# A change to a kernel

A Trainium2 kernel in Tile. Each change is traced through the code before it is run; then its result is given, and at the end why.

## The inputs

From the reference program:

~~~python
D_MODEL = 1024
BATCH = 1
SEQ = 512
DEPTH = 2
N_MIXERS = 2
RMS_EPS = 1e-6
GM_CHUNK = 128
GM_WIDTH = 2 * D_MODEL
GM_GROUPS = 8
GM_GROUP_DIM = GM_WIDTH // GM_GROUPS
RET_QK_DIM = 256
RET_HEADS = D_MODEL // RET_QK_DIM
RET_V_DIM = 2 * D_MODEL // RET_HEADS
RET_CHUNK = 128
ROPE_BASE = 10000.0
D_FF = 4 * D_MODEL
N_A = (DEPTH + 1) // 2
N_B = DEPTH // 2
kernel_name = "hybrid_gmlp_retention_trunk"
_drawn_inputs = setup_inputs
def setup_inputs(seed: int = 0) -> dict:
    key = jax.random.key(seed)
    ks = jax.random.split(key, 16)
    f32 = jnp.float32
    nrm = lambda k, shape, scale: jax.random.normal(k, shape, f32) * scale
    return {
        "x": nrm(ks[0], (BATCH, SEQ, D_MODEL), 1.0),
        "norm_mix_g": 1.0 + nrm(ks[1], (DEPTH, D_MODEL), 0.02),
        "norm_ffn_g": 1.0 + nrm(ks[2], (DEPTH, D_MODEL), 0.02),
        "a_w_in": nrm(ks[3], (N_A, D_MODEL, 2 * GM_WIDTH), D_MODEL ** -0.5),
        "a_b_in": nrm(ks[4], (N_A, 2 * GM_WIDTH), 0.02),
        "a_v_norm_g": 1.0 + nrm(ks[5], (N_A, GM_WIDTH), 0.02),
        "a_w_s": nrm(ks[6], (N_A, GM_GROUPS, GM_CHUNK, GM_CHUNK), GM_CHUNK ** -0.5),
        "a_b_s": 1.0 + nrm(ks[7], (N_A, GM_GROUPS, GM_CHUNK), 0.02),
        "a_w_out": nrm(ks[8], (N_A, GM_WIDTH, D_MODEL), GM_WIDTH ** -0.5),
        "b_w_in": nrm(ks[9], (N_B, D_MODEL, 2 * RET_HEADS * (RET_QK_DIM + RET_V_DIM)), D_MODEL ** -0.5),
        "b_head_norm_g": 1.0 + nrm(ks[10], (N_B, RET_HEADS * RET_V_DIM), 0.02),
        "b_w_out": nrm(ks[11], (N_B, RET_HEADS * RET_V_DIM, D_MODEL), (RET_HEADS * RET_V_DIM) ** -0.5),
        "mlp_w1": nrm(ks[12], (DEPTH, D_MODEL, D_FF), D_MODEL ** -0.5),
        "mlp_w2": nrm(ks[13], (DEPTH, D_FF, D_MODEL), D_FF ** -0.5),
        "final_norm_g": 1.0 + nrm(ks[14], (D_MODEL,), 0.02),
    }
def setup_inputs(seed=0):
    import zlib
    import numpy as np
    out = dict(_drawn_inputs(seed))
    spreads = {}
    factors = {'a_b_in': 2.947,
     'a_v_norm_g': 16.573,
     'a_b_s': 18.127,
     'b_head_norm_g': 147.601,
     'final_norm_g': 23.462,
     'norm_ffn_g': 4.578}
    for name, (base, spread) in spreads.items():
        noise = np.random.default_rng([zlib.crc32(name.encode()), seed]).standard_normal(out[name].shape)
        drawn = base * np.exp(spread * noise) if base else spread * noise
        out[name] = __import__('jax').numpy.asarray(drawn.astype(out[name].dtype))
    for name, factor in factors.items():
        out[name] = (out[name] * factor).astype(out[name].dtype)
    return out
~~~

## The kernel

This version passes the check below. Parts that the changes do not touch are left out, as marked.

~~~python
from contextlib import ExitStack
import numpy as np
import concourse.bass as bass
import concourse.tile as tile
from concourse import mybir
from concourse.masks import make_identity
from concourse._compat import with_exitstack
F32 = mybir.dt.float32
F32R = mybir.dt.float32r
I32 = mybir.dt.int32
AF = mybir.ActivationFunctionType
ALU = mybir.AluOpType
PSUM = bass.MemoryType.PSUM
P = 128
T = 512
D = 1024
KD = D // P
NT = T // P
FF = 4096
GW = 2048
H = 4
DK = 256
DV = 512
EPS = 1e-6
class Raw:
    def __init__(self, src, parts=1, adds=(), over=None):
        self.src, self.parts, self.tile, self.done = src, parts, None, 0
        self.adds, self.over, self.next, self.slot, self.split, self.uses = adds, over, None, None, 0, 0
        self.extra = True
        self.after = 0
        if over is not None:
            over.next = self
    def free(self):
        return self.split >= self.uses and (self.next is None or self.next.free())
class Piece:
    def __init__(self, raw, view, shape, raws=(), make=None, over=None):
        self.raws, self.view, self.shape = [raw, *raws], view, shape
        self.make, self.over = make, over
        self.src = self.hi = self.lo = None
def pieces_f(w, rows, cols):
    out = []
    for c in range(cols[0], cols[1], 256):
        raw = Raw(w[rows[0] : rows[1], c : c + 256].rearrange("(k p) n -> p k n", p=P))
        for i in range(2):
            out.append(Piece(raw, (slice(None), slice(None), slice(i * P, (i + 1) * P)), [P, 8, P]))
    return out
def pieces_t(w, rows, cols, parts=1):
    out = []
    for r in range(rows[0], rows[1], 512):
        raw = Raw(w[r : r + 512, cols[0] : cols[1]].rearrange("(k p) n -> p k n", p=P), parts)
        for i in range(2):
            out.append(Piece(raw, (slice(None), slice(2 * i, 2 * i + 2), slice(None)), [P, 2, 512]))
    return out
def pieces_o(w, rows, cols):
    out = []
    for c in range(cols[0], cols[1], 512):
        raw = Raw(w[rows[0] : rows[1], c : c + 512].rearrange("(k p) n -> p k n", p=P))
        for i in range(2):
            out.append(Piece(raw, (slice(None), slice(None), slice(i * 256, (i + 1) * 256)), [P, 4, 256]))
    return out
@with_exitstack
def trunk(ctx, tc, x, norm_mix_g, norm_ffn_g, a_w_in, a_b_in, a_v_norm_g, a_w_s, a_b_s, a_w_out,
# ... lines 63 to 65 left out
    keep = ctx.enter_context(tc.tile_pool(name="keep", bufs=1))
    wts = ctx.enter_context(tc.tile_pool(name="wts", bufs=3))
    bigp = ctx.enter_context(tc.tile_pool(name="bigp", bufs=17))
    work = ctx.enter_context(tc.tile_pool(name="work", bufs=2))
    psum = ctx.enter_context(tc.tile_pool(name="psum", bufs=6, space=PSUM))
    dram = ctx.enter_context(tc.tile_pool(name="dram", bufs=1, space=bass.MemoryType.DRAM))
    LOOK = 3
    extra = []
    def big(shape, dt, name):
        return bigp.tile(shape, dt, tag="big", name=name)
    def tmp(name, tag, bufs=2):
        return work.tile([P, T], F32, tag=tag, name=name, bufs=bufs)
    def zt(name):
        return tmp(name, "z", 4)
    def acc(name):
        return psum.tile([P, 512], F32, tag="acc", name=name, bufs=6)
    def mis(name):
        return psum.tile([P, 512], F32, tag="mis", name=name, bufs=2)
    def f32(ap):
        return ap.bitcast(F32)
    ident = keep.tile([P, P], F32, name="ident")
    onesr = keep.tile([P, P], F32R, name="onesr")
    rows = keep.tile([P, P], F32, name="rows")
    rows2 = keep.tile([16, P], F32, name="rows2")
    gT = keep.tile([P, 80], F32, name="gT")
    wide = keep.tile([P, D], F32, name="wide")
    rbc, r2bc = wide[:, 0:T], wide[:, T:D]
    r4 = keep.tile([P, NT], F32, name="r4")
    ssqv = keep.tile([P, NT, 4], F32, name="ssqv")
    rs4 = keep.tile([P, NT], F32, name="rs4")
    ssf = keep.tile([P, NT, 2], F32, name="ssf")
    ms0 = keep.tile([P, NT], F32, name="ms0")
    mhalf = keep.tile([P, 2 * NT], F32, name="mhalf")
    mone = keep.tile([P, NT], F32, name="mone")
    r2s = keep.tile([P, 2, NT], F32, name="r2s")
    ssh = keep.tile([P, H, NT], F32, name="ssh")
    msh = keep.tile([P, H, NT], F32, name="msh")
    rh = keep.tile([P, H, NT], F32, name="rh")
    ea = keep.tile([P, NT], F32, name="ea")
    keep.tile([P, 276], F32, name="fill")
    tok = [big([P, NT, 512], F32, f"tok{c}") for c in range(2)]
    hH, hL, hF = [None] * KD, [None] * KD, [None] * KD
# ... lines 108 to 122 left out
    MIX, FFN, VG, HG, BU = 0, 16, 32, 48, 64
    order, steps, raws, pending = [], [], [], []
    may, hold = {"extra": True}, []
    pos = {"raw": 0, "piece": 0, "low": 0, "done": 0}
    def load_part(r):
        s = r.src.shape[1] // r.parts
        i = r.done
        nc.sync.dma_start(out=r.tile[:, i * s : (i + 1) * s, :], in_=r.src[:, i * s : (i + 1) * s, :])
        r.done += 1
    def place(r):
        a, shape, name = raws.index(r), [P] + list(r.src.shape[1:]), f"raw{raws.index(r)}"
        if r.next is not None:
            return big(shape, F32, name)
        used = [x.slot for x in raws[:a] if x.slot is not None and not x.free()]
        if used.count("own") < 2:
            r.slot = "own"
            return wts.tile(shape, F32, tag="raw", name=name, bufs=2)
        for i, t in enumerate(extra if r.extra else ()):
            if i not in used:
                r.slot = i
                return t.rearrange("p (a b) -> p a b", a=shape[1])
        return None
    def load_raws():
        while pos["raw"] < len(raws):
            r = raws[pos["raw"]]
            if pos["done"] < r.after:
                return
            if r.over is not None:
                if r.over.split < r.over.uses:
                    return
                r.tile, r.done = r.over.tile, r.parts
            elif r.tile is None:
                t = place(r)
                if t is None:
                    return
                r.tile = t
            while r.done < r.parts:
                load_part(r)
            if hold is not None:
                hold.append(r)
            else:
                add_up(r)
            pos["raw"] += 1
    def add_up(r):
        for src in r.adds:
            nc.gpsimd.dma_start(out=r.tile, in_=src, accum_op=ALU.add)
    def release():
        nonlocal hold
        held, hold = hold, None
        for r in held:
            add_up(r)
    def prep_tiles(i):
        p = order[i]
        p.hi = wts.tile(p.shape, F32R, tag="wH", name=f"wH{i}", bufs=4)
        p.lo = wts.tile(p.shape, F32R, tag="wL", name=f"wL{i}", bufs=3)
# ... lines 178 to 192 left out
    def lower(low):
        while pos["low"] < min(low, len(order)):
            p = order[pos["low"]]
            nc.vector.tensor_sub(out=p.lo, in0=p.src, in1=f32(p.hi))
            for r in p.raws:
                r.split += 1
            pos["low"] += 1
            load_raws()
    def launch(g):
        if next(g, "end") != "end":
            pending.append(g)
    def advance():
        for g in list(pending):
            if next(g, "end") == "end":
                pending.remove(g)
    def flush():
        while pending:
            advance()
    def refill():
        n = pos["done"]
        prep(n + (LOOK if n >= 4 else 1), n + (LOOK - 1 if n >= 4 else 1))
    def step(fn, *ps):
        for p in ps:
            order.append(p)
            for r in p.raws:
                if r not in raws:
                    r.extra = may["extra"]
                    raws.append(r)
            for r in p.raws:
                r.uses += 1
        steps.append((fn, ps))
    def do(fn):
        step(lambda: fn())
    def mm3(ps, ah, al, bh, bl, start, stop, resumed=False):
        for i, (a, b) in enumerate(((ah, bh), (ah, bl), (al, bh))):
            nc.tensor.matmul(ps, lhsT=a, rhs=b, start=start and i == 0, stop=stop and i == 2, skip_group_check=resumed)
    state = {}
    ready = set()
    of = [None, None]
    def fresh_h(k, gcol, full=False):
        b = k // 4
        if of[b] != gcol:
            of[b] = gcol
            if b == 0:
                hH[4:] = hL[4:] = [None] * 4
            for h, n in ((hH, "hH"), (hL, "hL")):
                t = big([P, 4, T], F32R, f"{n}{4 * b}")
                h[4 * b : 4 * b + 4] = [t[:, i, :] for i in range(4)]
            if full:
                t = whole[b] = big([P, 4, T], F32, f"hF{4 * b}")
                hF[4 * b : 4 * b + 4] = [t[:, i, :] for i in range(4)]
    def turn(ps, k, ns=range(NT)):
        for n in ns:
            nc.tensor.transpose(ps[:, n * P : (n + 1) * P], tok[k // 4][:, n, (k % 4) * P : (k % 4 + 1) * P], ident)
    def chunk(k, ps, gcol):
        fresh_h(k, gcol)
        g = gT[:, gcol + k : gcol + k + 1]
        nc.scalar.activation(hH[k], ps, AF.Copy, scale=g)
        nc.vector.scalar_tensor_tensor(out=hL[k], in0=ps, scalar=g, in1=f32(hH[k]), op0=ALU.mult, op1=ALU.subtract)
    def turned_chunk(k, gcol, bank=mis):
        ps = bank(f"ht{k}")
        turn(ps, k)
        chunk(k, ps, gcol)
    def add_parts(b):
        whole[b] = big([P, 4, T], F32, f"hF{4 * b}")
        for i in range(4):
            nc.vector.tensor_add(out=whole[b][:, i, :], in0=f32(hH[4 * b + i]), in1=f32(hL[4 * b + i]))
    def tsq(n, c):
        nc.scalar.activation(tmp(f"tsq{n}{c}", "sq"), tok[c][:, n, :], AF.Square, accum_out=ssf[:, n, c : c + 1])
    def rsqrt(dst, a, n):
        nc.gpsimd.tensor_tensor(out=dst, in0=a, in1=mhalf[:, 0:n], op=ALU.pow)
    def over_tokens(v):
        return v.unsqueeze(2).broadcast_to([P, NT, P])
    def by_token(v):
        return v.rearrange("p (n j) -> p n j", j=P)
    diag_mask = ident.unsqueeze(1).broadcast_to([P, NT, P])
    def split(src, name, low=nc.vector):
        tag = "uz" if src.shape[1] == T else "small"
        hi, lo = [work.tile(list(src.shape), F32R, tag=tag, name=f"{name}_{i}", bufs=2) for i in range(2)]
        nc.scalar.copy(out=hi, in_=src)
        low.tensor_tensor(out=lo, in0=src, in1=f32(hi), op=ALU.subtract)
        return hi, lo
    def sum_squares():
        a = work.tile([P, NT], F32, tag="ms", name="ms", bufs=2)
        nc.vector.tensor_tensor(out=a, in0=ssf[:, :, 0], in1=ssf[:, :, 1], op=ALU.add)
        nc.vector.tensor_scalar(out=a, in0=a, scalar1=1.0 / D, scalar2=EPS, op0=ALU.mult, op1=ALU.add)
        return a
    def root(dst, power):
        a = sum_squares()
        nc.gpsimd.tensor_tensor(out=dst, in0=a, in1=power[:, 0:NT], op=ALU.pow)
    def spread(src, dst, name):
        d = []
        for part in split(src, f"sp_{name}"):
            dg = work.tile([P, T], F32R, tag="uz", name=f"dg{len(d)}_{name}", bufs=2)
            nc.vector.tensor_tensor(out=by_token(dg), in0=diag_mask, in1=over_tokens(f32(part)), op=ALU.mult)
            d.append(dg)
        yield
        ps = mis(f"bc_{name}")
        nc.tensor.matmul(ps, lhsT=onesr, rhs=d[0], start=True, stop=False)
        nc.tensor.matmul(ps, lhsT=onesr, rhs=d[1], start=False, stop=True)
        nc.scalar.copy(out=dst, in_=ps)
    def norm(name):
        root(r4, mhalf)
        yield
        yield from spread(r4, rbc, name)
    def norm_squares():
        root(r2s[:, 0, :], mone)
        nc.vector.tensor_scalar(out=r2s[:, 1, :], in0=r2s[:, 0, :], scalar1=-1.0, scalar2=0.0, op0=ALU.mult, op1=ALU.add)
    def mm_f(p, ps, bH, bL, ks, last):
        for k in ks:
            mm3(ps, p.hi[:, k, :], p.lo[:, k, :], bH[k], bL[k], k == 0, k == last)
    def mm_o(p, t, ps, bH, bL):
        ts = slice(t * P, (t + 1) * P)
        for k in range(4):
            mm3(ps, p.hi[:, k, ts], p.lo[:, k, ts], bH[:, k, :], bL[:, k, :], k == 0, k == 3)
    def feat(p, bufs, evac, name, behind=None, bank=acc, first=False):
        def run(p):
            ps = bank(name)
            mm_f(p, ps, *bufs(), range(8), 7)
            advance()
            refill()
            if first:
                launch(evac(ps))
            if behind:
                behind()
            if not first:
                launch(evac(ps))
        step(run, p)
    def feat_late(p, q, bufs, evacs, name, between=None, behind=None):
        def run(p, q):
            pa, pb = acc(f"{name}a"), acc(f"{name}b")
            flush()
            for i, (r, ps, ks) in enumerate(((p, pa, range(4)), (q, pb, range(4)), (p, pa, range(4, 8)), (q, pb, range(4, 8)))):
                mm_f(r, ps, *bufs(), ks, 7)
                if i == 0 and between:
                    between()
            advance()
            refill()
            if behind:
                behind()
            launch(evacs[0](pa))
            launch(evacs[1](pb))
        step(run, p, q)
    def tokens(plist, bufs, evac, name, behind=None, last=None, banks=(acc,) * 4):
        accs = {}
        behind = behind or {}
        def one(i):
            def run(p):
                if i == 0:
                    for n in range(NT):
                        accs[n] = banks[n](f"{name}_{n}")
                aH, aL = bufs()
                for n in range(NT):
                    s = slice(n * P, (n + 1) * P)
                    for k in range(2):
                        kk = 2 * i + k
                        mm3(accs[n], aH[kk][:, s], aL[kk][:, s], p.hi[:, k, :], p.lo[:, k, :], kk == 0, kk == 7)
                advance()
                refill()
                if i in behind:
                    behind[i]()
                if i == 3:
                    for n in range(NT):
                        launch(evac(n, accs[n]))
            return run
        for i, p in enumerate(plist[:2] if last else plist):
            step(one(i), p)
        if last:
            step(lambda *ps: last(bufs, accs, evac, *ps), *plist[2:])
    def hs():
        return hH, hL
    def seven(w, row, col, a, dst, name, plan=range(7), behind={}, after={}, last=None, apart=False, scaled=False, swap=False, new=False, auto=True, middle=None, deep=1):
        def part(i, j, b):
            r, c = row + 512 * (deep * i + b), col + 512 * (1 - j if swap else j)
            return w[r : r + 512, c : c + 512].rearrange("(k p) n -> p k n", p=P)
        t1, pl = [], [[] for _ in range(7)]
# ... lines 369 to 375 left out
        t1 = t1[0] if deep == 1 else t1
        parts, banks, top = {}, {}, 4 * deep - 1
        BANK = "acbacda" if apart else "acbacaa"
        FIRST = (0, 1, 2, 5) if apart else (0, 1, 2)
        OUT = [[((0, 0), ALU.add)], [((1, 1), ALU.add)], [((0, 0), ALU.add)], [((0, 1), ALU.subtract)], [((0, 1), ALU.add)],
# ... lines 381 to 385 left out
        due = [q for outs in OUT for q, _ in outs]
        def add_to(m, n, t, op, bank):
            m, n = 2 * m + t, 1 - n if swap else n
            v, sign = dst[n][:, m, :], op == ALU.subtract
            if (m // 2, n) in fresh:
                nc.scalar.activation(v, bank, AF.Copy, scale=-1.0 if sign else 1.0)
            elif scaled:
                nc.vector.scalar_tensor_tensor(out=v, in0=bank, scalar=r2s[:, int(sign), m : m + 1], in1=v, op0=ALU.mult, op1=ALU.add)
            else:
                nc.vector.tensor_tensor(out=v, in0=v, in1=bank, op=op)
        def one(s, i, hook=None):
            then = dict(zip(plan, plan[1:])).get(s) if auto else None
            def run(p):
                bk = BANK[s]
                form(s)
                if i == 0 and s in FIRST:
                    banks[bk] = [acc(f"sm{name}{bk}{t}") for t in range(2)]
                for t in range(2):
                    for k in range(2):
                        kk = 2 * i + k
                        mm3(banks[bk][t], *parts[s](kk, t), p.hi[:, k, :], p.lo[:, k, :], s in FIRST and kk == 0, kk == top, True)
                advance()
                refill()
                if i == 0 and then is not None:
                    form(then)
                if (s, i) in behind:
                    behind[s, i]()
                if hook:
                    hook()
                if 2 * i + 1 == top:
                    for (m, n), op in OUT[s]:
                        for t in range(2):
                            add_to(m, n, t, op, banks[bk][t])
                        due.remove((m, n))
                        if (m, n) not in due:
                            ready.add(("unit", name, m, 1 - n if swap else n))
                        fresh.discard((m, 1 - n if swap else n))
                    if s in after:
                        after[s]()
            return run
        def ending(p, q, hook=None):
            (m, n), op = OUT[plan[-1]][0]
            form(plan[-1])
            for t in range(2):
                bk = banks[BANK[plan[-1]]][t]
                for kk in range(top - 3, top + 1):
                    r = (p, q)[kk // 2 % 2]
                    mm3(bk, *parts[plan[-1]](kk, t), r.hi[:, kk % 2, :], r.lo[:, kk % 2, :], False, kk == top, True)
                if middle:
                    if t == 0:
                        prep(pos["done"] + 2, pos["done"] + 1)
                    middle(t)
                add_to(m, n, t, op, bk)
                last(t)
                if t == 0 and hook:
                    hook()
        def form(s):
            if s not in parts:
                parts[s] = a(s)
        if not auto:
            regs = [lambda hook, s=s, i=i: step(one(s, i, hook), pl[s][i]) for s in plan for i in range(2 * deep)]
            if last:
                regs[-2:] = [lambda hook: step(lambda p, q: ending(p, q, hook), *pl[plan[-1]][-2:])]
            return t1, form, regs
        turns = [lambda s=s: [step(one(s, i), pl[s][i]) for i in range(2)] for s in plan]
        if last:
            turns[-1] = lambda: step(ending, *pl[plan[-1]])
        return t1, form, turns
    lo_t, hi_t = slice(0, T // 2), slice(T // 2, T)
    def half(v):
        return v.rearrange("p (k t) -> p k t", t=T // 2)
    def side_split(sp):
        return lambda k, t: tuple(sp[:, j, k, t * P : (t + 1) * P] for j in range(2))
    def side_acts(src2, name, direct=None, own=False):
        sums = {}
        def block(h, ts, c):
            return src2(h)[:, 2 * c : 2 * c + 2, ts]
        def room(kind, c):
            if not own:
                return half(tmp(f"s{kind}{name}{c}", "uz" if kind == "a" else "sq"))
            if "all" not in sums:
                sums["all"] = big([P, 4, T], F32, f"sa{name}")
            return half(sums["all"][:, c if kind == "a" else 2 + c, :])
        def src(s, c):
            if s in (0, 2, 6):
                return block(*((0, lo_t), None, (1, lo_t), None, None, None, (1, hi_t))[s], c)
            if s == 1:
                sums["s", c] = room("a", c)
                nc.vector.tensor_sub(out=sums["s", c], in0=block(0, hi_t, c), in1=block(1, hi_t, c))
            elif s == 3:
                assert (name, 1) in made
                nc.vector.tensor_sub(out=sums["s", c], in0=sums["s", c], in1=block(0, lo_t, c))
            elif s == 4:
                assert (name, 3) in made
                nc.vector.tensor_add(out=sums["s", c], in0=sums["s", c], in1=block(1, lo_t, c))
            else:
                sums["d", c] = room("d", c)
                nc.vector.tensor_sub(out=sums["d", c], in0=block(0, lo_t, c), in1=block(0, hi_t, c))
                return sums["d", c]
            return sums["s", c]
        def make(s):
            if direct and s in (0, 2, 6):
                return direct(s)
            sp = big([P, 2, 4, T // 2], F32R, f"sp{name}{s}")
            vs = []
            for c in range(2):
                vs.append(src(s, c))
                nc.scalar.copy(out=sp[:, 0, 2 * c : 2 * c + 2, :], in_=vs[c])
            for c in range(2):
                hi, lo = (sp[:, j, 2 * c : 2 * c + 2, :] for j in range(2))
                nc.vector.tensor_sub(out=lo, in0=vs[c], in1=f32(hi))
            made[name, s] = sp
            return side_split(sp)
        return make
    made = {}
    def direct_h(s):
        k0, t0 = {0: (0, 0), 2: (4, 0), 6: (4, 2)}[s]
        return lambda k, t: tuple(v[k0 + k][:, (t0 + t) * P : (t0 + t + 1) * P] for v in (hH, hL))
    def side_h(name):
        return side_acts(lambda h: whole[h], name, direct_h, True)
    def side_a(b, name):
        return side_acts(lambda h: aF[b + h], name)
    class Lazy(dict):
        def __init__(self, name):
            self.name = name
        def __missing__(self, n):
            self[n] = big([P, NT, DV], F32, f"{self.name}{n}")
            return self[n]
    win = a_w_in[0]
    vA, vB = Lazy("v0"), Lazy("v2")
    gu, bx = {}, {}
    def v_raw(j):
        return (vA, vB)[j // 2][j % 2]
    xb = x.rearrange("o (n p) d -> p (o n) d", p=P)
    def load_x(b, h=None):
        s = slice(0, 256) if h is None else slice(h * P, (h + 1) * P)
        nc.sync.dma_start(out=tok[b // 2][:, :, 256 * (b % 2) + s.start : 256 * (b % 2) + s.stop], in_=xb[:, :, b * 256 + s.start : b * 256 + s.stop])
    def load_bias(j):
        assert j != 3 or {("e", 0, n) for n in range(NT)} <= ready
        t = bx[j] = r2bc if j in (0, 3) else tmp(f"bv{j}", "uz")
        nc.sync.dma_start(out=t, in_=a_b_in[0, GW + 512 * j : GW + 512 * (j + 1)].partition_broadcast(P))
    def load_ws():
        bx["ws"] = big([P, 2, 8, P], F32, "ws")
        nc.sync.dma_start(out=bx["ws"][:, 0], in_=a_w_s[0].rearrange("g t s -> t g s"))
    def columns(src, lo, hi):
        n = hi - lo
        ps = mis(f"g_t{lo}")
        nc.tensor.transpose(ps[:, 0:n], src[0:n, :], ident[0:n, 0:n])
        nc.vector.tensor_copy(gT[:, lo:hi], ps[:, 0:n])
# ... lines 535 to 549 left out
    def ws_prep():
        w = bx["ws"]
        for i in range(2):
            ps = mis(f"wst{i}")
            for g in range(4):
                nc.tensor.transpose(ps[:, g * P : (g + 1) * P], w[:, 0, 4 * i + g, :], ident)
            nc.scalar.copy(out=w[:, 1, 4 * i : 4 * i + 4, :], in_=ps.rearrange("p (g t) -> p g t", t=P))
        nc.gpsimd.affine_select(out=w[:, 1], in_=w[:, 1], pattern=[[0, 8], [1, P]], compare_op=ALU.is_ge, fill=0.0, base=0, channel_multiplier=-1)
        ready.add("ws")
        bsh = bx["bs"] = w[:, 0]
        nc.sync.dma_start(out=bsh, in_=a_b_s[0].partition_broadcast(P))
    def evac_part(j, ns):
        for n in ns:
            assert ("unit", "ab"[j // 2], n // 2, j % 2) in ready, (j, n)
            z, v = zt(f"vz{j}_{n}"), v_raw(j)[:, n, :]
            nc.vector.scalar_tensor_tensor(out=v, in0=v, scalar=r4[:, n : n + 1], in1=bx[j], op0=ALU.mult, op1=ALU.add)
            nc.scalar.activation(v, v, AF.Gelu_apprx_tanh)
            nc.scalar.activation(z, v, AF.Square, accum_out=ssqv[:, n, j : j + 1])
            ready.add(("e", j, n))
    def v_stats():
        assert {("e", j, n) for j in range(4) for n in range(NT)} <= ready
        s = work.tile([P, NT], F32, tag="ms", name="ssv", bufs=2)
        a = work.tile([P, NT], F32, tag="ms2", name="msv", bufs=1)
        nc.vector.tensor_reduce(out=s, in_=ssqv, op=ALU.add, axis=mybir.AxisListType.X)
        nc.vector.tensor_scalar(out=a, in0=s, scalar1=1.0 / GW, scalar2=EPS, op0=ALU.mult, op1=ALU.add)
        rsqrt(rs4, a, NT)
        ready.add("stats")
        v_scale(0)
    def v_scale(j):
        assert "stats" in ready
        for n in range(NT):
            v = v_raw(j)[:, n, :]
            nc.scalar.activation(v, v, AF.Copy, scale=rs4[:, n : n + 1])
        ready.add(("vsc", j))
    def evac_u(f):
        def ev(ps):
            j, c = f // 4, f % 4
            if c == 0:
                gu[j] = big([P, 4, T], F32, f"gu{j}")
            while "rbc" not in state:
                yield
            z = zt(f"uz{f}")
            nc.vector.tensor_mul(z, ps, rbc)
            nc.scalar.activation(gu[j][:, c, :], z, AF.Gelu_apprx_tanh, bias=gT[:, BU + f : BU + f + 1])
            ready.add(("gu", f))
        return ev
    def gate(f):
        j, c, g = f // 4, f % 4, f // 2
        ps = mis(f"sg{f}")
        for n in range(NT):
            nc.tensor.matmul(ps[:, n * P : (n + 1) * P], lhsT=v_raw(j)[:, n, c * P : (c + 1) * P], rhs=bx["ws"][:, 1, g, :], start=True, stop=True)
        assert {("gu", f), ("vsc", j), "ws"} <= ready, f
        s = zt(f"sg{f}")
        nc.vector.scalar_tensor_tensor(
            out=s.rearrange("p (n t) -> p n t", t=P),
            in0=ps.rearrange("p (n t) -> p n t", t=P),
            scalar=gT[:, VG + f : VG + f + 1],
            in1=bx["bs"][:, g : g + 1, :].broadcast_to([P, NT, P]),
            op0=ALU.mult,
            op1=ALU.add,
        )
        nc.gpsimd.tensor_tensor(out=gu[j][:, c, :], in0=s, in1=gu[j][:, c, :], op=ALU.mult)
        ready.add(("gy", f))
    late = {}
    LATE = MIX + 8
    def late_chunks(gcol, ns):
        for k in range(4, KD):
            turn(late[k], k, ns)
        for k in range(4, KD):
            chunk(k, late[k], gcol)
        if gcol == LATE:
            whole[1] = big([P, 4, T], F32, "hF4")
            for k in range(4, KD):
                nc.scalar.activation(whole[1][:, k - 4, :], late[k], AF.Copy, scale=gT[:, gcol + k : gcol + k + 1])
    def kept(make):
        got = {}
        def a(s):
            if s not in got:
                got[s] = make(s)
            return got[s]
        return a
    def middle_turn(gcol):
        def middle(t):
            for k in (2 * t, 2 * t + 1):
                turned_chunk(k, gcol, acc if t else mis)
        return middle
    def last_turn(n, others=(2, 3)):
        tsq(n, 1)
        for k in (4, 5) if n % 2 else (6, 7):
            late[k] = (mis if n % 2 else acc)(f"ht{k}")
            turn(late[k], k, others)
    def output(w, src, check, name, gcol):
        makes = [kept(side_acts(lambda h, b=b: src(2 * h + b), f"{name}{b}", None, True)) for b in range(2)]
        def half_of(s, b):
            check(s, b)
            return makes[b](s)
        def a(s):
            got = [half_of(s, b) for b in range(2)]
            return lambda kk, t: got[kk // 4](kk % 4, t)
# ... lines 649 to 669 left out
    def nxt(g, times=1):
        return lambda: [next(g, None) for _ in range(times)]
# ... lines 672 to 674 left out
    def two_chunks(i):
        prep(i + 2)
        for k in (2 * i + 2, 2 * i + 3):
            x_chunk(k)
        if i > 0:
            for n in (2 * i - 2, 2 * i - 1):
                tsq(n, 0)
    def first_chunk(k):
        p = order[0]
        x_chunk(k, [lambda: nc.scalar.copy(out=p.hi[:, k, :], in_=p.raws[0].tile[:, k, :]),
                    lambda: nc.vector.tensor_sub(out=p.lo[:, k, :], in0=p.raws[0].tile[:, k, :], in1=f32(p.hi[:, k, :]))])
    def u0(i):
        def run(p):
            if i == 0:
                for n in range(4):
                    accs0[n] = acc(f"u0_{n}")
            if i in (1, 2):
                two_chunks(i)
            for k in range(2):
                kk = 2 * i + k
                if i == 0 and k == 1:
                    two_chunks(0)
                if i == 3:
                    prep(5 + k)
                    for n in (2 * k, 2 * k + 1):
                        tsq(n, 1)
                wh, wl = p.hi[:, k, :], p.lo[:, k, :]
                for j, (h, w) in enumerate(((hH, wh), (hH, wl), (hL, wh))):
                    if kk == 0 and j == 1:
                        first_chunk(1)
                    for n in range(4):
                        nc.tensor.matmul(accs0[n], lhsT=w[:, n * P : (n + 1) * P], rhs=h[kk], start=kk == 0 and j == 0, stop=kk == 7 and j == 2)
                if i == 2 and k == 0:
                    columns(rows, 16, 80)
            if i == 3:
                next(nrm)
                prep(8)
                next(nrm)
                for n in range(4):
                    launch(evac_u(n)(accs0[n]))
                release()
# ... lines 716 to 719 left out
    def load_ahead():
        extra.extend(big([P, 2048], F32, f"morew{i}") for i in range(2))
        load_raws()
    def rbc_ready():
        next(nrm, None)
        state["rbc"] = True
    PLAN_V = (0, 2, 1, 3, 4, 5, 6)
    PLAN_G = (1, 4, 0, 3, 5, 2, 6)
    side_g = kept(side_h("a"))
    (tA, form_a, prodA), (tB, _, prodB) = [seven(win, 0, GW + 1024 * i, side_g, (vA, vB)[i], "ab"[i], (PLAN_V, PLAN_G)[i], new=True, auto=False) for i in range(2)]
    def reload(c):
        tok[c] = big([P, NT, 512], F32, f"tok{c}")
        nc.sync.dma_start(out=tok[c], in_=xb[:, :, 512 * c : 512 * (c + 1)])
    def gates_ready(s, b):
        assert {("gy", 4 * (2 * h + b) + c) for h in ((0,) if s in (0, 5) else (0, 1)) for c in range(4)} <= ready, (s, b)
    half_y, tY, form_y, prodY = output(a_w_out[0], lambda i: gu[i], gates_ready, "yo", FFN)
    def act_a(word):
        kind, nums = word[0], [int(d, 16) for d in word[1:]]
        return {
# ... lines 739 to 748 left out
            "t": lambda: [reload(c) for c in nums],
            "X": lambda: extra.append(big([P, 2048], F32, f"more{pos['done']}")),
            "x": extra.clear,
        }[kind]
    play("""
        v v(B) u v(f1) +v v v(e001,f3,x) v u(X) u v(f4,b1) v v(b2) v(L) u(f5) v(e101) v v v +w w w w w(e023) w(W) w
        w(b3) w w(e123) w w w w(e201,e301) w(e323) u(e223) u(x,S) u(c1) u(g0,g1,c2) u(g2,t0,g5,g3,c3,g8) u(g6,X) +o
        u(o50,g7,g4) u(ga,o00,g9,gc,o01) o(gb,t1) o o(o51,gd) o(gf) o(o10) o o(ge) o o o o(X,o20,o21) o o(o11,o30)
        o(o31) o o o(o40) o o(o41) o o o o(o60,x) o o o o(o61)
    """, act_a, {"v": [tA], "w": [tB], "o": tY}, u=[lambda hook, f=f: feat(ul[f // 4][f % 4], hs, evac_u(f), f"u{f}", hook, mis if f < 8 else acc) for f in range(4, 16)],
        v=prodA, w=prodB, o=prodY)
    may["extra"] = True
    aF = {}
    def evac_n(l, q, i):
        def ev(ps):
            b = 2 * q + i // 4
            if i % 4 == 0:
                aF[b] = big([P, 4, T], F32, f"aF{l}{q}_{i}")
            a = aF[b][:, i % 4, :]
            nc.scalar.activation(a, ps, AF.Relu)
            nc.scalar.activation(a, a, AF.Square)
            return iter(())
        return ev
    def dense(l, between):
        pl = pieces_f(mlp_w1[l], (0, D), (0, 1024))
        do(lambda: extra.append(big([P, 2048], F32, f"more{l}")))
        feat_late(pl[0], pl[1], hs, (evac_n(l, 0, 0), evac_n(l, 0, 1)), f"up{l}0", between)
        for i in range(2, 8):
            feat(pl[i], hs, evac_n(l, 0, i), f"up{l}0_{i}", norm_squares if i == 2 else None)
        for q in range(2):
            pl = pieces_f(mlp_w1[l], (0, D), (1024 * (q + 1), 1024 * (q + 2)))
            _, form, products = seven(mlp_w2[l], 1024 * q, 0, side_a(2 * q, f"{l}{q}"), tok, f"{l}{q}", scaled=True)
            do(lambda f=form: f(0))
            i = j = 0
            for what in "upupupupupupupu":
                if what == "p":
                    products[j]()
                    j += 1
                else:
                    feat(pl[i], hs, evac_n(l, q + 1, i), f"up{l}{q + 1}_{i}", bank=mis)
                    i += 1
    def dense_end(l, plan3, ahead, hooked, after3, last, more, middle=None):
        pl = pieces_f(mlp_w1[l], (0, D), (3072, 4096))
        hooks2, hooks3 = {}, {}
        _, form2, prod2 = seven(mlp_w2[l], 2048, 0, side_a(4, f"{l}2"), tok, f"{l}2", (0, 1, 2, 3, 5, 4, 6), hooks2, scaled=True)
        t3, form3, prod3 = seven(mlp_w2[l], 3072, 0, side_a(6, f"{l}3"), tok, f"{l}3", plan3, hooks3, after3, last, True, True, middle=middle)
        def forms(x):
            return lambda: [(form2, form3)[int(w[0]) - 2](int(w[1])) for w in x.split()]
        hooks2.update({k: forms(v) for k, v in ahead.items() if k in ((5, 0), (6, 0))})
        hooks3.update({(int(k[0]), int(k[1])): forms(v) for k, v in ahead.items() if isinstance(k, str)})
        for k, v in hooked.items():
            first = hooks3.get(k)
            hooks3[k] = (lambda a=first, b=v: (a(), b())) if first else v
        do(lambda: form2(0))
        i = 0
        left = {"p": list(prod2), "P": list(prod3)}
        for what in "upupuupuupuuppPpPPPPPP":
            if what == "u":
                feat(pl[i], hs, evac_n(l, 3, i), f"up{l}3_{i}", forms(ahead[i]) if i in ahead else None, mis)
                i += 1
                if i == 5:
                    raws.append(t3)
                if i == 8:
                    more()
# ... lines 813 to 817 left out
    QW, KW, VW, GWT = 0, H * DK, 2 * H * DK, 2 * H * DK + H * DV
    POFF = [0, 0, 384, 640]
    tab, qk, vv, pp = {}, {}, {}, {}
    vF, gF = [Lazy("vF0"), Lazy("vF2")], [Lazy("gF0"), Lazy("gF2")]
    stored = {}
    def keep_sums(s):
        stored[s] = dram.tile([P, 2, 4, T // 2], F32, name=f"sums{s}")
        nc.sync.dma_start(out=stored[s], in_=f32(made["v", s]))
    def fetched(s):
        if s in (0, 2, 6):
            return direct_h(s)
        sp = big([P, 2, 4, T // 2], F32R, f"spx{s}")
        nc.gpsimd.dma_start(out=sp, in_=stored[s])
        return side_split(sp)
    def twofold(c, dst, side, name, plan, swap=False):
        return seven(bw, 0, c, side, dst, name, plan, swap=swap, new=True, auto=False)
    sides = [kept(side_h("v")), kept(fetched)]
    tV, form_v, prodV = zip(*[twofold(VW + 1024 * i, vF[i], sides[i], "vw"[i], (PLAN_V, PLAN_G)[i]) for i in range(2)])
    tG, form_g, prodG = zip(*[twofold(GWT + 1024 * i, gF[i], sides[i], "gj"[i], PLAN_G, True) for i in range(2)])
    def load_decay(h):
        tab[h] = tmp(f"dec{h}", "ssq", 1)
        nc.sync.dma_start(out=tab[h], in_=decay[:, h, :])
    def load_trig():
        for i, t in enumerate((rbc, r2bc)):
            nc.sync.dma_start(out=t, in_=trig[:, i, :])
        load_decay(0)
    def more0():
        do(lambda: extra.clear())
        do(load_trig)
# ... lines 847 to 853 left out
    def values(h):
        return vF[h // 2][h % 2]
    def gates(h):
        return gF[h // 2][h % 2]
    def split_v(h, ns):
        if 0 in ns:
            vv[h] = [big([P, NT, DV], F32R, f"vv{n}{h}") for n in "HL"]
        for n in ns:
            hi, lo, v = vv[h][0][:, n, :], vv[h][1][:, n, :], values(h)[:, n, :]
            assert {("unit", "vw"[h // 2], n // 2, h % 2), "r4"} <= ready, (h, n)
            ready.add(("v", h, n))
            r = r2s[:, 0, n : n + 1]
            nc.scalar.activation(hi, v, AF.Copy, scale=r)
            nc.vector.scalar_tensor_tensor(out=lo, in0=v, scalar=r, in1=f32(hi), op0=ALU.mult, op1=ALU.subtract)
    def silu(h, ns):
        for n in ns:
            g = gates(h)[:, n, :]
            assert {("unit", "gj"[h // 2], n // 2, h % 2), "r4"} <= ready, (h, n)
            ready.add(("g", h, n))
            nc.scalar.activation(g, g, AF.Silu, scale=r4[:, n : n + 1])
# ... lines 874 to 892 left out
    def qk_steps(h):
        out = []
        for which in range(2):
            c0 = (QW, KW)[which] + h * DK
            pl = pieces_f(bw, (0, D), (c0, c0 + DK))
            got = []
            def evac(ps, which=which, got=got):
                got.append(ps)
                return rope(h, which, *got) if len(got) == 2 else iter(())
# ... lines 902 to 907 left out
    def scores(h, j):
        assert {("qk", h, 0), ("qk", h, 1)} <= ready
        if j == 0:
            pp[h, 0] = [work.tile([P, T], F32R, tag="uz", name=f"p{i}{h}", bufs=2) for i in "HL"]
        elif (h, 1) not in pp:
# ... lines 913 to 920 left out
        def gen():
            pm = tmp(f"pm{h}{j}", "sq")
            hi, lo = pp[h, j]
            nc.vector.tensor_mul(pm[:, :n], ps[:, :n], tab[h][:, :n])
            nc.scalar.copy(out=hi, in_=pm[:, :n])
            yield
            nc.vector.tensor_sub(out=lo, in0=pm[:, :n], in1=f32(hi))
            ready.add(("p", h, j))
            if {("p", h, i) for i in range(NT)} <= ready and h + 1 < H:
                load_decay(h + 1)
        launch(gen())
    def av(h, n):
        vhi, vlo = vv[h]
        assert {(x, h, j) for x in "pv" for j in range(n + 1)} | {("g", h, n)} <= ready, (h, n)
        ps = mis(f"av{h}{n}")
        for j in range(n + 1):
            s = slice((n - j) * P, (n - j + 1) * P)
            mm3(ps, pp[h, j][0][:, s], pp[h, j][1][:, s], vhi[:, j, :], vlo[:, j, :], j == 0, j == n)
        def gen():
            y, ss, ms, r = gates(h)[:, n, :], ssh[:, h, n : n + 1], msh[:, h, n : n + 1], rh[:, h, n : n + 1]
            nc.vector.tensor_tensor(out=y, in0=ps, in1=y, op=ALU.mult)
            nc.scalar.activation(tmp(f"sqh{h}{n}", "sq"), ps, AF.Square, accum_out=ss)
            yield
            nc.vector.tensor_scalar(out=ms, in0=ss, scalar1=1.0 / DV, scalar2=ea[:, n : n + 1], op0=ALU.mult, op1=ALU.add)
            rsqrt(r, ms, 1)
            nc.scalar.activation(y, y, AF.Copy, scale=r)
            ready.add(("y", h, n))
        launch(gen())
    def turned(h, c, bank=acc):
        if h not in rF:
            rF[h] = big([P, 4, T], F32, f"ryF{h}")
        assert {("y", h, n) for n in range(NT)} <= ready, h
        ready.add(("t", h, c))
        ps = bank(f"yt{h}{c}")
        for n in range(NT):
            nc.tensor.transpose(ps[:, n * P : (n + 1) * P], gates(h)[:, n, c * P : (c + 1) * P], ident)
        g = gT[:, HG + 4 * h + c : HG + 4 * h + c + 1]
        nc.scalar.activation(rF[h][:, c, :], ps, AF.Copy, scale=g)
        if h < 2 and {("t", h, i) for i in range(4)} <= ready:
            stored["y", h] = dram.tile([P, 4, T], F32, name=f"ys{h}")
            nc.sync.dma_start(out=stored["y", h], in_=rF[h])
    rF = {}
    def fetch_y(h):
        rF[h] = big([P, 4, T], F32, f"ryG{h}")
        nc.sync.dma_start(out=rF[h], in_=stored["y", h])
        ready.add(("f", h))
    def put_away():
        for c in range(2):
            stored["tok", c] = dram.tile([P, NT, 512], F32, name=f"tokd{c}")
            nc.sync.dma_start(out=stored["tok", c], in_=tok[c])
            tok[c] = None
    def bring_back(c):
        tok[c] = big([P, NT, 512], F32, f"tokr{c}")
        nc.sync.dma_start(out=tok[c], in_=stored["tok", c])
    def begin_values():
        extra.clear()
        whole[0] = None
        for k in range(4, KD):
            turn(late[k], k, (0,))
    def token_factors():
        a = sum_squares()
        nc.vector.tensor_scalar(out=ea, in0=a, scalar1=EPS, scalar2=0.0, op0=ALU.mult, op1=ALU.add)
        nc.gpsimd.tensor_tensor(out=r4, in0=a, in1=mhalf[:, 0:NT], op=ALU.pow)
        nc.gpsimd.tensor_tensor(out=r2s[:, 0, :], in0=a, in1=mone, op=ALU.pow)
        ready.add("r4")
    def heads_ready(s, b):
        assert {("t", 2 + b, c) for c in range(4) if s not in (0, 5)} | {("f", b)} <= ready, (s, b)
    half_r, tO, form_o, prodO = output(b_w_out[0], lambda i: rF[i], heads_ready, "ro", FFN + 8)
    def act(word):
        kind, nums = word.rstrip("0123456789"), [int(d) for d in word if d.isdigit()]
# ... lines 991 to 1019 left out
    """, act, {"G": tG[:1], "w": tV[1:], "j": tG[1:], "o": tO}, v=prodV[0], g=prodG[0], w=prodV[1], j=prodG[1], o=prodO,
        Q=qs[:1], q=qs[1:])
    may["extra"] = True
    def half_done(n, c):
        xv = tok[c][:, n, :]
        nc.scalar.activation(tmp(f"fsq{c}{n}", "sq"), xv, AF.Square, accum_out=ssf[:, n, c : c + 1])
        nc.vector.tensor_scalar(out=ms0[:, n : n + 1], in0=ssf[:, n, c : c + 1], scalar1=1.0 / D, scalar2=EPS, op0=ALU.mult, op1=ALU.add)
        nc.gpsimd.tensor_tensor(out=xv, in0=xv, in1=wide[:, 512 * c : 512 * (c + 1)], op=ALU.mult)
    fin = {}
    def total(n, c):
        nc.scalar.activation(tmp(f"fsq{c}{n}", "sq"), tok[c][:, n, :], AF.Square, accum_out=ssf[:, n, c : c + 1])
    def root1(n, c):
        a, y = [work.tile([P, 1], F32, tag=f"f{i}", name=f"f{i}_{n}", bufs=2) for i in "ay"]
        nc.vector.scalar_tensor_tensor(out=a, in0=ssf[:, n, c : c + 1], scalar=1.0 / D, in1=ms0[:, n : n + 1], op0=ALU.mult, op1=ALU.add)
        rsqrt(y, a, 1)
        fin[n] = y
    def way_out(n, c):
        for i in (0, 1) if c is None else (c, 1 - c):
            cols, o = slice(512 * i, 512 * (i + 1)), zt(f"out{i}{n}")
            if i == c:
                nc.vector.scalar_tensor_tensor(out=o, in0=tok[i][:, n, :], scalar=fin[n], in1=wide[:, cols], op0=ALU.mult, op1=ALU.mult)
            else:
                nc.scalar.activation(o, tok[i][:, n, :], AF.Copy, scale=fin[n])
            (nc.sync if i == c or c is None else nc.scalar).dma_start(out=out[0, n * P : (n + 1) * P, cols], in_=o)
    def first_out():
        prep(len(order))
        for n in (0, 1):
            total(n, 1)
        for n in (0, 1):
            nc.gpsimd.tensor_tensor(out=tok[1][:, n, :], in0=tok[1][:, n, :], in1=wide[:, 512:D], op=ALU.mult)
        for n in (0, 1):
            root1(n, 1)
        for n in (0, 1):
            way_out(n, None)
    def last_out(t):
        total(2 + t, 0)
        if t == 1:
            way_out(2, 0)
        root1(2 + t, 0)
        if t == 1:
            way_out(3, 0)
    def load_gain():
        nc.sync.dma_start(out=wide, in_=final_norm_g.partition_broadcast(P))
    def more1():
        do(load_gain)
        do(lambda: extra.append(big([P, 2048], F32, "more12")))
# ... lines 1066 to 1075 left out
        raws[0].tile = raws[0].tile or place(raws[0])
# ... lines 1077 to 1087 left out
    def warm_up(n):
        warm = mis("warm")
        for _ in range(n):
            nc.tensor.matmul(warm[:, 0:P], lhsT=ident, rhs=ident, start=True, stop=True)
# ... lines 1092 to 1102 left out
_INS = ["x", "norm_mix_g", "norm_ffn_g", "a_w_in", "a_b_in", "a_v_norm_g", "a_w_s", "a_b_s", "a_w_out",
        "b_w_in", "b_head_norm_g", "b_w_out", "mlp_w1", "mlp_w2", "final_norm_g"]
_OUTS = [((1, T, D), "float32")]
def _tables():
    f = np.float32
    lin = np.arange(DK // 2, dtype=f) * f(1.0 / (DK // 2 - 1))
    lin[-1] = 1.0
    inv = f(1.0) / np.power(10000.0, lin.astype(np.float64)).astype(f)
    ang = (np.arange(T, dtype=f)[:, None] * inv[None, :]).astype(np.float64)
    trig = np.stack([np.cos(ang).T, np.sin(ang).T], axis=1).astype(f)
    lg = np.log((f(1.0) - f(2.0) ** (f(-5.0) - np.arange(H, dtype=f))).astype(f)).astype(np.float64)
    diff = np.arange(T)[None, :] - np.arange(P)[:, None]
    dec = np.where(diff[None] >= 0, np.exp(lg[:, None, None] * np.maximum(diff, 0)[None]), 0.0)
    dec = (dec * DK**-0.5).astype(f).transpose(1, 0, 2)
    return np.ascontiguousarray(trig), np.ascontiguousarray(dec)
def kernel(**inputs):
# ... lines 1119 to 1125 left out
    for name, a in given:
        a = np.ascontiguousarray(a)
        arrays[f"in_{name}_dram"] = a
        args.append(nc.dram_tensor(f"in_{name}_dram", a.shape, mybir.dt.from_np(a.dtype), kind="ExternalInput").ap())
    for i, (shape, dtype) in enumerate(_OUTS):
        dt = mybir.dt.from_np(np.dtype(dtype))
        args.append(nc.dram_tensor(f"out_{i}_dram", shape, dt, kind="ExternalOutput").ap())
# ... lines 1133 to 1135 left out
    got = tuple(r.results[0][f"out_{i}_dram"] for i in range(len(_OUTS)))
    return got[0]
~~~

## The check

Each version is built for the chip and then run in the instruction-level simulator with its race detector on. The run must end, and the outputs must be finite and agree with the reference within bounds. A version can fail by a data race, a semaphore race, a deadlock, NaN or inf, wrong values, a read of memory that it has not written, or a refusal by the build. The simulator fills memory that was never written with NaN and refuses most reads of bytes that still belong to an earlier tile. Tile gives a tile its slot at its first write; tiles of one tag take their slots in the order in which the code first writes them, while other ready work may be reordered; a deadlock over slots is found when the kernel is built.

## Change 1, to the kernel above

~~~diff
--- before.py
+++ after.py
@@ -140,7 +140,7 @@
         for i, t in enumerate(extra if r.extra else ()):
             if i not in used:
                 r.slot = i
-                return t.rearrange("p (a b) -> p a b", a=shape[1])
+                return t[:, 0 : shape[1] * shape[2]].rearrange("p (a b) -> p a b", a=shape[1])
         return None
     def load_raws():
         while pos["raw"] < len(raws):
@@ -455,7 +455,7 @@
     def half(v):
         return v.rearrange("p (k t) -> p k t", t=T // 2)
     def side_split(sp):
-        return lambda k, t: tuple(sp[:, j, k, t * P : (t + 1) * P] for j in range(2))
+        return lambda k, t: tuple(sp[:, j, k, slice(0, T // 2) if t is None else slice(t * P, (t + 1) * P)] for j in range(2))
     def side_acts(src2, name, direct=None, own=False):
         sums = {}
         def block(h, ts, c):
@@ -500,7 +500,7 @@
     made = {}
     def direct_h(s):
         k0, t0 = {0: (0, 0), 2: (4, 0), 6: (4, 2)}[s]
-        return lambda k, t: tuple(v[k0 + k][:, (t0 + t) * P : (t0 + t + 1) * P] for v in (hH, hL))
+        return lambda k, t: tuple(v[k0 + k][:, (t0 + (t or 0)) * P : (t0 + (2 if t is None else t + 1)) * P] for v in (hH, hL))
     def side_h(name):
         return side_acts(lambda h: whole[h], name, direct_h, True)
     def side_a(b, name):
@@ -769,20 +769,91 @@
             nc.scalar.activation(a, a, AF.Square)
             return iter(())
         return ev
+    def seven_up(w, c0, a, dst, name, hooks):
+        plan = (1, 0, 4, 3, 5, 2, 6)
+        p00, p01, p10, p11 = (w[512 * i : 512 * i + 512, c0 + 256 * j : c0 + 256 * j + 256].rearrange("(k p) n -> p k n", p=P)
+                              for i in range(2) for j in range(2))
+        t1 = Raw(p00, adds=[p01])
+        t2 = Raw(p11, adds=[p11], over=t1)
+        t4 = Raw(p10, adds=[p10], over=t2)
+        pieces = [Piece(r, (slice(None),) * 3, [P, 4, 256]) for r in (Raw(p00), t1, Raw(p10), t2, Raw(p11), Raw(p01, adds=[p11]), t4)]
+        outs = {0: (0, 0), 1: (1, 1), 2: (0, 0), 3: (0, 1), 4: (0, 1), 5: (1, 1), 6: (1, 0)}
+        banks = {}
+        def one(s):
+            def run(p):
+                bk, (m, n) = "acbacaa"[s], outs[s]
+                if s < 3:
+                    banks[bk] = (acc if s == 2 else mis)(f"{name}{bk}")
+                bank = half(banks[bk])
+                for f in range(2):
+                    for k in range(4):
+                        c = slice(f * P, (f + 1) * P)
+                        mm3(bank[:, f, :], p.hi[:, k, c], p.lo[:, k, c], *a(s)(k, None), s < 3 and k == 0, k == 3, True)
+                advance()
+                refill()
+                hooks.pop(s, lambda: None)()
+                v = dst()[:, 2 * n : 2 * n + 2, 256 * m : 256 * m + 256]
+                if s == 6:
+                    nc.scalar.activation(v, bank, AF.Relu)
+                elif s in (0, 1, 3):
+                    nc.scalar.activation(v, bank, AF.Copy, scale=-1.0 if s == 3 else 1.0)
+                else:
+                    nc.vector.tensor_tensor(out=v, in0=v, in1=bank, op=ALU.subtract if s == 5 else ALU.add)
+                    nc.scalar.activation(v, v, AF.Relu)
+                if s not in (0, 1, 3):
+                    nc.scalar.activation(v, v, AF.Square)
+            return run
+        return t1, [lambda s=s: step(one(s), pieces[s]) for s in plan]
     def dense(l, between):
         pl = pieces_f(mlp_w1[l], (0, D), (0, 1024))
         do(lambda: extra.append(big([P, 2048], F32, f"more{l}")))
         feat_late(pl[0], pl[1], hs, (evac_n(l, 0, 0), evac_n(l, 0, 1)), f"up{l}0", between)
+        side = kept(side_h(f"d{l}"))
+        ups = (1, 2)
+        runs = {}
+        def block(q, r):
+            def dst():
+                b = 2 * q + r
+                if b not in got:
+                    got[b] = aF[b] = big([P, 4, T], F32, f"aF{l}{q}_{4 * r}")
+                return got[b]
+            runs[q, r] = seven_up(mlp_w1[l], 1024 * q + 512 * r, side, dst, f"up{l}{q}{r}", {})
+        got = {}
+        for q in ups:
+            for r in range(2):
+                block(q, r)
+        sums = {2: lambda: add_parts(0), 3: lambda: add_parts(1), 4: lambda: side(1), 5: lambda: side(3), 6: lambda: side(4), 7: lambda: side(5)}
+        def behind(i):
+            def f():
+                if i == 2:
+                    norm_squares()
+                sums[i]()
+            return f
         for i in range(2, 8):
-            feat(pl[i], hs, evac_n(l, 0, i), f"up{l}0_{i}", norm_squares if i == 2 else None)
+            feat(pl[i], hs, evac_n(l, 0, i), f"up{l}0_{i}", behind(i))
+            if i == 5:
+                raws.append(runs[1, 0][0])
         for q in range(2):
             pl = pieces_f(mlp_w1[l], (0, D), (1024 * (q + 1), 1024 * (q + 2)))
-            _, form, products = seven(mlp_w2[l], 1024 * q, 0, side_a(2 * q, f"{l}{q}"), tok, f"{l}{q}", scaled=True)
+            _, form, products = seven(mlp_w2[l], 1024 * q, 0, side_a(2 * q, f"{l}{q}"), tok, f"{l}{q}", scaled=True, auto=False)
             do(lambda f=form: f(0))
+            if q + 1 in ups:
+                d = list(products)
+                us = runs[q + 1, 0][1] + runs[q + 1, 1][1]
+                for i in range(14):
+                    us[i]()
+                    if i == 3:
+                        raws.append(runs[q + 1, 1][0])
+                    if i == 10 and (q + 2, 0) in runs:
+                        raws.append(runs[q + 2, 0][0])
+                    s = i // 2
+                    d.pop(0)((lambda f=form, s=s: f(s + 1)) if i % 2 == 0 and s < 6 else None)
+                continue
             i = j = 0
             for what in "upupupupupupupu":
                 if what == "p":
-                    products[j]()
+                    for _ in range(2):
+                        products[2 * j + _]((lambda f=form, s=j: f(s + 1)) if _ == 0 and j < 6 else None)
                     j += 1
                 else:
                     feat(pl[i], hs, evac_n(l, q + 1, i), f"up{l}{q + 1}_{i}", bank=mis)
~~~

### Trace

1. The hunks in order.
 - `place`: an `extra` tile is sliced to `shape[1] * shape[2]` columns before its rearrange.
 - `side_split`: `t is None` selects all 256 tokens.
 - `direct_h`: `t is None` selects 256 tokens of `hH`/`hL`.
 - `seven_up`: new seven-product up-projection with a chain `t1`, `t2`, `t4` (tag "big"), pieces [P,4,256], `mis`/`acc` banks, and writes into `aF` blocks.
 - `dense`, first part: `side` is a kept set of activation sums, made behind products 4..7. `add_parts` makes two more "big" tiles, and `raws.append(runs[1, 0][0])` follows i == 5.
 - `dense`, loop: `seven(..., auto=False)`. For q = 0 and 1 the 14 steps of `seven_up` alternate with the 14 steps of `seven`.

2. `place`: a raw of [P,4,256] takes 1024 of the 2048 columns of an extra tile. The old shapes 8*256 and 4*512 take all 2048, so they are unchanged. This closes.

3. `side_split` and `direct_h`: with t = None and s = 6, t0 = 2, so the slice is 256 to 512. With s = 0 it is 0 to 256. With t = 1 the bounds match the old ones. This closes.

4. Operands of `seven_up`: lhsT is `p.hi[:, k, c]`, [128,128], and rhs is [128,256] in F32R. The output `bank[:, f, :]` is 256 columns, so both halves fill one 2 KiB bank. ScalarE and VectorE read it, each with one PSUM input. All of this is legal.

5. Weights: t1 = p00+p01, t2 = t1+p11, t4 = t2+p10. `load_raws` reuses the tile only once `r.over.split` reaches `r.over.uses`, so the earlier sum has been split before the accumulate. The algebra fits the sums of `side_acts` (X0hi−X1hi, minus X0lo, plus X1lo, and X0lo−X0hi). This closes.

6. Order of sums: `side(1)` runs behind i = 4, `side(3)` behind 5, `side(4)` behind 6 and `side(5)` behind 7. The asserts on `made` hold, and `whole` is refilled behind i = 2 and 3. The `sa` tile and the two `hF` tiles can be released after `side(5)`.

7. Output order. `plan = (1, 0, 4, 3, 5, 2, 6)` with `outs` 3:(0,1) and 4:(0,1). Does something write v(0,1) before product 4 reads it? Product 1 writes v(1,1) and product 0 writes v(0,0). Product 4 then takes the else branch, `in0=v`, on v(0,1) of a tile made by `big` for this block. Its first writer is product 3, one step later, which copies −bank over the result. So product 4 reads bytes nobody has written under that name. If the kernel builds, this is met on every schedule.

8. Bits in bank "a": the loop is f outside, k inside, with start at k == 0 for each f. In product 0, f = 0 ends with its bits set. Then f = 1 issues `start`, which, as the Trainium skill's PSUM page states, clears the bits of the whole 2 KiB bank in the written quadrants. Product 3 with start False then overwrites the f = 0 half instead of adding, so P0 is lost there. Bank "c" (products 1 and 4) loses P1 the same way. This is a wrong value, reached only by a run.

9. Slots of tag "big": `bufs=17`. Does the interleaved q = 0 part fit? Live throughout:
 - `tok`: 2.
 - `hH`/`hL`: 2 + 2 = 4, needed by `direct_h` and by later up-projections.
 - the kept sums sp1, sp3, sp4, sp5: 4, needed again for q = 1.
 - the extra tile `more`: 1.
 - `aF[0]` and `aF[1]`: 2, read by `side_a` until s = 5 and s = 6.
 The subtotal is 13. In addition come `aF[2]`, the `seven_up` chain, the `seven` chain and the `sp` tiles of `side_a`. With one of each that is 17, and `form(s + 1)` asks for a second `sp` while s is still in use.
 The passing code, without the four kept sums and the second chain, needs about 14.

10. Second `sp` alone: sp1 can wait for the last matmul of product 0, which does not read sp1. That wait ends by itself, so 18 wanted at this point is not yet a cycle.

11. Next, i = 7. `us[7]` is product 1 of block (1,1), and its `dst()` creates `aF[3]`, first written there. By then block (1,0)'s chain is free after `us[6]`, but block (1,1)'s chain is live until `us[13]`. Live without any `sp`: 13 + `aF[2]` + `aF[3]` + one `seven_up` chain + the `seven` chain = 17. Nothing is left for the next `sp` of `side_a`, made by `form(4)` at i = 6 or `form(5)` at i = 8. First writes of one tag go in code order, so `aF[3]` takes what the older `sp` frees and the following `sp` waits.

12. Can anything free a slot without that `sp`? The chain of `seven` ends with its last piece; the lines that build it are partly left out, but the printed `t1`, returned and appended to `raws` as `t3`, shows one chain, and side 6 (X1hi) pairs with its last sum. That piece belongs to the final steps. The `seven_up` chain ends at `us[13]`. Both need weight pieces behind the waiting product in tags "wH" (4) and "wL" (3), which are also first written in code order. The waiting `sp` is written ahead of their splits in the code, and `tc.manual_schedule()` keeps that order on each engine, so the later ones cannot be split. `aF[0]` and `aF[1]` are read by later sums, and the four d-sums by q = 1. No release remains, so the wait is circular.

13. Earlier pressure is similar: `raws.append(runs[1, 1][0])` after i == 3 puts block (1,1)'s t1 before t4 of block (1,0) in `raws`, so both chains live together. That is 13 + 1 + 2 + 1 = 17 without an `sp`, already full at about i = 4 to 6.

14. Weighing: the over-committed "big" tag is found when the kernel is built, before any run. Its count rests on the `seven` chain living to its last product, partly in unprinted lines. If slots happened to suffice, step 7's read of unwritten bytes is certain and comes next, with step 8's lost sums behind it. A pass is ruled out by steps 7 and 8; the forecast is a deadlock over slots, with the unwritten read as the alternative.

Verdict before the run: it deadlocks (chance of passing: 2 in 100).

### Result

The version deadlocked.

~~~text
DeadlockException: Deadlock detected!
Tile raw49_2645 (needed by I-2646, InstDMACopy from kernel.py::130) is waiting for a slot of tag 'raw' of pool 'wts' (bufs=2); all of that tag's slots are held by raw43_2455, raw48_2605.
Tile sp001_2607 (needed by I-2610, InstTensorCopy from kernel.py::493) is waiting for a slot of tag 'big' of pool 'bigp' (bufs=17); all of that tag's slots are held by aF00_0_2303, aF00_4_2423, aF01_0_2585, hH0_2165, hH4_2249, hL0_2166, hL4_2250, more0_2230, raw39_2019, raw44_2457, raw46_2499, spd01_2415, spd03_2460, spd04_2502, spd05_2540, tok0_1365, tok1_1593.
If the tiles on a line above must be live at the same time, raise bufs= for their tag or give some of them another tag.
  line 1204, in kernel: with _tile.TileContext(nc) as tc:
~~~

## Trying a fix

Steps 9 and 13 found it: big's 17 holders include chains raw39, raw44 and raw46 plus aF01_0, so sp001 starves; raw49 waits behind. The patch builds seven_up sums in non-chain slots and drops early appends. Steps 7 and 8 need mending too; mis avoids seven's six acc banks.

~~~diff
--- before.py
+++ after.py
@@ -771,10 +771,10 @@
         return ev
     def seven_up(w, c0, a, dst, name, hooks):
-        plan = (1, 0, 4, 3, 5, 2, 6)
+        plan = (1, 0, 3, 4, 5, 2, 6)
         p00, p01, p10, p11 = (w[512 * i : 512 * i + 512, c0 + 256 * j : c0 + 256 * j + 256].rearrange("(k p) n -> p k n", p=P)
                               for i in range(2) for j in range(2))
         t1 = Raw(p00, adds=[p01])
-        t2 = Raw(p11, adds=[p11], over=t1)
-        t4 = Raw(p10, adds=[p10], over=t2)
+        t2 = Raw(p00, adds=[p01, p11])
+        t4 = Raw(p00, adds=[p01, p11, p10])
         pieces = [Piece(r, (slice(None),) * 3, [P, 4, 256]) for r in (Raw(p00), t1, Raw(p10), t2, Raw(p11), Raw(p01, adds=[p11]), t4)]
         outs = {0: (0, 0), 1: (1, 1), 2: (0, 0), 3: (0, 1), 4: (0, 1), 5: (1, 1), 6: (1, 0)}
@@ -784,10 +784,10 @@
                 bk, (m, n) = "acbacaa"[s], outs[s]
                 if s < 3:
-                    banks[bk] = (acc if s == 2 else mis)(f"{name}{bk}")
+                    banks[bk] = mis(f"{name}{bk}")
                 bank = half(banks[bk])
                 for f in range(2):
                     for k in range(4):
                         c = slice(f * P, (f + 1) * P)
-                        mm3(bank[:, f, :], p.hi[:, k, c], p.lo[:, k, c], *a(s)(k, None), s < 3 and k == 0, k == 3, True)
+                        mm3(bank[:, f, :], p.hi[:, k, c], p.lo[:, k, c], *a(s)(k, None), s < 3 and f == 0 and k == 0, k == 3, True)
                 advance()
                 refill()
@@ -832,6 +832,4 @@
         for i in range(2, 8):
             feat(pl[i], hs, evac_n(l, 0, i), f"up{l}0_{i}", behind(i))
-            if i == 5:
-                raws.append(runs[1, 0][0])
         for q in range(2):
             pl = pieces_f(mlp_w1[l], (0, D), (1024 * (q + 1), 1024 * (q + 2)))
@@ -843,8 +841,4 @@
                 for i in range(14):
                     us[i]()
-                    if i == 3:
-                        raws.append(runs[q + 1, 1][0])
-                    if i == 10 and (q + 2, 0) in runs:
-                        raws.append(runs[q + 2, 0][0])
                     s = i // 2
                     d.pop(0)((lambda f=form, s=s: f(s + 1)) if i % 2 == 0 and s < 6 else None)
~~~

Without seven_up chains, the peak is tok 2, hH/hL 4, kept sums 4, more 1, aF 4, one seven chain and one sp: exactly 17. A second sp waits for a product that needs no later slot. Product 3 now writes before product 4, and one start clears each bank. The exact fit, raw slots shared with more pieces, and the left-out body of prep are the risks; success is likelier than failure. Chance of passing: 66 in 100.

The patched version passed the check.

The run confirms that the patched version builds and meets the bounds; it was not run on a chip. The patch cures the slot wait and keeps the seven-product up-projections. It gives up the shared weight tile (`t2` and `t4` are summed afresh, with two and three adds) and the early queueing of `t1`. No run tested the separate weight sums, the plan order, the `start` flag, the move to `mis` or the dropped appends alone, so none is proven by itself.

## Why change 1 failed

The rule, which the message bears out: a tile of a tag waits until one of its slots is released, and a slot is released only after the last use of its tile. The wait ends by itself only if the last use of some holder does not depend, directly or through other waits, on the waiting tile.

Here the list is full when `form(1)`, called by the hook of `d[0]`, asks for its sum. The kept sums serve until q = 1, `side_a` still reads `aF[0]`, and the `seven` chain waits for the product that needs the new sum. The early appends let the `t1` of block (1,1) take a slot beside the unfinished chain of block (1,0). That chain ends with `t4`, which by a count of `raws` comes after raw49, and raw49 still waits for a slot of tag `raw`.

Before the change, these lines had neither kept sums nor up-projection chains in tag "big", so a second `side_a` sum still had room.

On a chip. The build stops while the instructions are being ordered, so no program exists and nothing reaches a chip.

The trace in hindsight. Steps 9 and 13 decided it. Step 10 is false in "is not yet a cycle": the second `sp`, asked for by `form(1)`, is the one that starves. `sp000` is not among the holders, so the wait for product 0 did end; its slot likely went to `aF01_0`, which the code writes first. Step 11 blames "`form(4)` at i = 6 or `form(5)` at i = 8" with `aF[3]` live; only `aF01_0` exists, at i = 0. Step 13's "already full at about i = 4 to 6" is late too: the message numbers raw46 2499, ahead of `spd04_2502`, so it was placed before i = 0. Step 12 partly rested on left-out lines of `seven`; one chain of `seven` in the list supports it. Steps 7 and 8 hold against the code. The failing build stopped before either could show, and the patched version mends both, so no run showed them alone.

To carry over. When a change keeps extra tiles of a shared tag alive across steps or queues weight chains early, count the tag's holders at the first new request, with look-ahead loads included, rather than only at the later peak.
